# A change to a kernel

A Trainium2 kernel in raw Bass. Each change is traced through the code before it is run; then its result is given, and at the end why.

## The inputs

From the reference program:

~~~python
D_MODEL = 1024
BATCH = 1
SEQ = 512
DEPTH = 1
BLOCK = 128
EPS = 1e-6
MLA_HEADS = 8
MLA_NOPE = 64
MLA_ROPE = 32
MLA_V = 64
MLA_KV_RANK = 256
ROPE_THETA = 10000.0
DIL_PATTERNS = ((128, 1), (512, 4), (2048, 16))
N_DIL_GROUPS = 3
DIL_HEADS = 8
DIL_HEAD_DIM = 64
N_EXPERT_GROUPS = 4
EXPERTS_PER_GROUP = 8
N_EXPERTS = N_EXPERT_GROUPS * EXPERTS_PER_GROUP
TOP_K_EXPERT = 2
D_FF_EXPERT = 256
MLA_Q_COLS = MLA_HEADS * (MLA_NOPE + MLA_ROPE)
DIL_COLS = 3 * N_DIL_GROUPS * DIL_HEADS * DIL_HEAD_DIM
GATE_COLS = 2 * D_MODEL
IN_COLS = MLA_Q_COLS + MLA_KV_RANK + MLA_ROPE + DIL_COLS + GATE_COLS
DEPTH_2 = 2
HEAD_DIM = 64
MOBA_HEADS = 8
SB_HEADS = 8
MOBA_WIDTH = MOBA_HEADS * HEAD_DIM
SB_WIDTH = SB_HEADS * HEAD_DIM
ATTN_IN = 3 * (MOBA_WIDTH + SB_WIDTH)
ATTN_OUT = MOBA_WIDTH + SB_WIDTH
MOBA_BLOCK = 256
MOBA_TOPK = 3
MOBA_Q_CHUNK = 32
SB_Q_BLOCK = 128
ROPE_THETA_2 = 500000.0
ROPE_DIMS = HEAD_DIM // 4
GDN_HEADS = 8
GDN_HEAD_DIM = 128
GDN_CONV = 4
def setup_inputs(seed=0):
    out = dict(first_inputs(seed))
    for name, value in second_inputs(seed + 1).items():
        if name != "x":
            out[name + "_2"] = value
    return out
def setup_inputs(seed=0):
    import zlib
    import numpy as np
    out = dict(_drawn_inputs(seed))
    spreads = {}
    factors = {'norm_attn': 4.388,
     'b_gate': 8.0,
     'norm_ckv': 5.895,
     'q_norm_mla': 8.0,
     'k_norm_mla': 8.0,
     'q_norm_dil': 8.0,
     'k_norm_dil': 5.146,
     'b_router_group': 59.16,
     'b_router_expert': 21.522,
     'norm_mix_g_2': 3.19,
     'norm_ffn_g_2': 13.592,
     'gdn_norm_g_2': 26.694,
     'norm_ffn': 5.57}
    for name, (base, spread) in spreads.items():
        noise = np.random.default_rng([zlib.crc32(name.encode()), seed]).standard_normal(out[name].shape)
        drawn = base * np.exp(spread * noise) if base else spread * noise
        out[name] = jnp.asarray(drawn.astype(out[name].dtype))
    for name, factor in factors.items():
        out[name] = (out[name] * factor).astype(out[name].dtype)
    return out
~~~

## The kernel

This version passes the check below. Parts that the changes do not touch are left out, as marked.

~~~python
from contextlib import ExitStack
import numpy as np
import concourse.bass as bass
from concourse import mybir
F32 = mybir.dt.float32
F32R = mybir.dt.float32r
I32 = mybir.dt.int32
U32 = mybir.dt.uint32
ALU = mybir.AluOpType
ACT = mybir.ActivationFunctionType
AX = mybir.AxisListType
P = 128
S = 512
NT = S // P
D = 1024
KD = D // P
# ... lines 17 to 20 left out
GROUPS, DIL_H, HD = 3, 8, 64
# ... lines 22 to 30 left out
H = 8
# ... lines 32 to 43 left out
C_GATE = C_DIL + 3 * GROUPS * DIL_H * HD
def constants():
    r = np.arange(P)
    part, col = r[:, None], r[None, :]
# ... lines 48 to 55 left out
    same = (part - col) % (DIL[2] // STRIDE) == 0
# ... lines 57 to 85 left out
    at, n, out = {}, 0, []
    for name, a in parts.items():
        a = np.asarray(a, np.float32)
        at[name] = (n, a.shape[1])
# ... lines 90 to 93 left out
    out, at = {}, 0
# ... lines 95 to 101 left out
ROWS = offsets([("qmla", MLA_D), ("kmla", MLA_D), ("b_rg", N_GRP), ("b_re", NE), ("a_log", H), ("dt_bias", H)])
class Count:
    def __init__(self, k, engine, name):
        self.k, self.engine, self.n, self.base = k, engine, 0, 0
        self.sem = k.semaphore(name)
        k.counts.append(self)
    def one(self):
        self.n += 1
        self.k.recent[self.engine] = (self.sem, self.n)
        return self.sem, 1
    def at(self, i):
        return self.sem, self.base + i
    def last(self):
        return self.sem, self.n
class Chunk:
    def __init__(self, slot, kt, n, src):
        self.slot, self.src, self.kt = slot, src, kt
# ... lines 119 to 128 left out
class Weights:
    def __init__(self, slots):
        self.slots = slots
    def plan(self, w, c0, n, kt=KD, k0=0):
        slot = self.slots.pop(0)
        self.slots.append(slot)
        return Chunk(slot, kt, n, w[k0 * P:(k0 + kt) * P, c0:c0 + n].rearrange("(k p) n -> p k n", p=P))
class Unit:
    def __init__(self, k, i, chunk):
        self.i, self.chunk, self.kt = i, chunk, chunk.kt
        self.hi, self.lo = k.splits[i % len(k.splits)]
class Block:
    def __init__(self, k, i, chunk, k0, n):
        self.i, self.chunk, self.k0, self.kt, self.n = i, chunk, k0, chunk.kt, n
        self.hi, self.lo = (t[:, 0:chunk.kt * n].rearrange("p (k n) -> p k n", n=n) for t in k.wide[i % 3])
class Kernel:
    def __init__(self, nc, ctx, io, at):
        self.nc, self.ctx, self.io, self.at_ = nc, ctx, io, at
# ... lines 147 to 150 left out
        self.shifted = Count(self, "ACT", "shifted")
# ... lines 152 to 154 left out
        self.hi = Count(self, "ACT", "hi")
# ... lines 156 to 158 left out
        self.padded_pool = Count(self, "POOL", "padded_pool")
# ... lines 160 to 170 left out
        self.pool_lo = Count(self, "POOL", "pool_lo")
        self.pool_units = 0
        self.scaled = Count(self, "DVE", "scaled")
# ... lines 174 to 179 left out
        self.evacuated = Count(self, "DVE", "evacuated")
        self.lo = Count(self, "DVE", "lo")
        self.merged = Count(self, "DVE", "merged")
        self.added = Count(self, "DVE", "added")
# ... lines 184 to 195 left out
        self.weighed = Count(self, "PE", "weighed")
        self.finished = Count(self, "PE", "finished")
        self.product = Count(self, "PE", "product")
# ... lines 199 to 205 left out
        self.bank = [ctx.enter_context(nc.psum_tensor(f"bank{i}", [P, 512], F32)) for i in range(8)]
        self.weight_slots = [Slot(self.sb(f"weights{i}", [P, 2048]), self.semaphore(f"weights{i}_in"))
                             for i in range(4)]
        self.weights = Weights(list(self.weight_slots))
        self.scr = [self.sb(f"scratch{i}", [P, 512]) for i in range(13)]
        self.xT = self.sb("xT", [P, KD, S])
        self.mod = self.sb("mod", [P, 2, 6, KD])
# ... lines 213 to 230 left out
    def meet(self):
        nc = self.nc
        for engine in (nc.tensor, nc.scalar, nc.vector, nc.gpsimd):
            for name in ("PE", "ACT", "DVE", "POOL"):
                if name in self.recent:
                    engine.wait_ge(*self.recent[name])
        self.next_stage()
    def pair(self, name, n):
        return self.sb(name + "_hi", [P, n, S], F32R), self.sb(name + "_lo", [P, n, S], F32R)
    def split_area(self, n):
        self.splits = [(self.sb(f"w_hi{i}", [P, KD, P], F32R), self.sb(f"w_lo{i}", [P, KD, P], F32R))
                       for i in range(n)]
    def const(self, name, rows=P):
        a, n = self.at_[name]
        first = self.at_["dist0"][0]
# ... lines 246 to 254 left out
    both = (k.mixed[:, row:row + 4, :].rearrange("p a t -> p (a t)"), k.arena[:, 0:4 * S])
# ... lines 256 to 259 left out
def load_weights_sp(k, chunks):
    sp = k.nc.sync
    for ch in chunks:
        for mark in ch.prev.freed:
            sp.wait_ge(*mark)
        sp.dma_start(ch.w, ch.src).then_inc(ch.slot.sem, 16)
def split_hi_act(k, u):
    act = k.nc.scalar
    act.wait_ge(*u.chunk.ready)
    if u.i >= len(k.splits):
        act.wait_ge(*k.product.at(u.i - len(k.splits) + 1))
    act.copy(u.hi[:, 0:u.kt, :], u.chunk.w).then_inc(*k.hi.one())
def split_lo_dve(k, u):
    dve = k.nc.vector
    dve.wait_ge(*k.hi.at(u.i + 1))
    dve.tensor_tensor(u.lo[:, 0:u.kt, :], u.chunk.w, u.hi[:, 0:u.kt, :].bitcast(F32), ALU.subtract
                      ).then_inc(*k.lo.one())
    u.chunk.freed = [k.lo.last()]
def split_lo_pool(k, u):
    pool = k.nc.gpsimd
    pool.wait_ge(*k.hi.at(u.i + 1))
    pool.tensor_tensor(u.lo[:, 0:u.kt, :], u.chunk.w, u.hi[:, 0:u.kt, :].bitcast(F32), ALU.subtract
                       ).then_inc(*k.pool_lo.one())
    u.chunk.freed = [k.pool_lo.last()]
# ... lines 284 to 287 left out
def plan_blocks(k, w, c0, n, first=0):
# ... lines 289 to 309 left out
    pe, (hi, lo), r = k.nc.tensor, k.h, b.k0 + kk
# ... lines 311 to 317 left out
    for kk in range(b.kt):
        mm = block_rows_pe(k, b, kk, bank, tokens, b.k0 + kk == KD - 1)
# ... lines 320 to 327 left out
        for kk in range(b.kt):
# ... lines 329 to 348 left out
    for kk in range(KD):
        pe.wait_ge(*k.h_hi.at(kk + 1))
        for x, bank in ((u, banks[0]), (v, banks[1])):
# ... lines 352 to 356 left out
        for x, bank in ((u, banks[0]), (v, banks[1])):
# ... lines 358 to 362 left out
    for kk in range(KD):
# ... lines 364 to 368 left out
    for kk in range(KD):
        pe.matmul(bank[:], u.lo[:, kk, :], act[0][:, kk, :], start=False, stop=False)
    for kk in range(KD):
        pe.wait_ge(*k.scaled.at(kk + 1))
        mm = pe.matmul(bank[:], u.hi[:, kk, :], act[1][:, kk, :], start=False, stop=kk == KD - 1)
    mm.then_inc(*k.product.one())
def split_product_pe(k, u, act, bank, first=True, last=True, rows=None):
    pe = k.nc.tensor
    pe.wait_ge(*low_mark(k, u))
    for kk in range(u.kt):
# ... lines 379 to 382 left out
        mm = pe.matmul(bank[:], u.lo[:, kk, :], act[0][:, kk, :], start=False, stop=last and kk == u.kt - 1)
# ... lines 384 to 387 left out
    for kk in range(KD):
# ... lines 389 to 398 left out
    for kk in groups:
# ... lines 400 to 415 left out
def fold_act(k, j, first=0):
    act = k.nc.scalar
    if j == KD - 1:
        root_table_act(k)
    act.wait_ge(*k.added.at(first + j + 1))
    if j >= 3:
        act.wait_ge(*k.folded.at(j - 2))
    act.activation(k.scr[10 if j == 0 else 11 + j % 2][:], k.xT[:, j, :], ACT.Square).then_inc(*k.squared.one())
def fold_pool(k):
    pool = k.nc.gpsimd
    for j in range(1, KD - 1):
        pool.wait_ge(*k.squared.at(j + 1))
        if j > 1:
            pool.wait_ge(*k.folded.at(j - 1))
        pool.tensor_tensor(k.scr[10][:], k.scr[10][:], k.scr[11 + j % 2][:], ALU.add).then_inc(*k.folded.one())
def fold_end_dve(k):
    dve = k.nc.vector
    dve.wait_ge(*k.squared.at(KD))
    dve.wait_ge(*k.folded.at(KD - 2))
    dve.tensor_tensor(k.scr[10][:], k.scr[10][:], k.scr[11 + (KD - 1) % 2][:], ALU.add).then_inc(*k.totalled.one())
def fill_pe(k, bank, n):
    for _ in range(n):
        k.nc.tensor.matmul(bank[:, 0:2 * P], k.const("ident"), k.consts[:, 0:2 * P], start=True, stop=True)
def norm_sum_pe(k):
    for i in range(NT):
        mm = k.nc.tensor.matmul(k.bank[3][:, i:i + 1], k.scr[10][:, i * P:(i + 1) * P], k.const("ones")[:, 0:1],
                                start=True, stop=True)
# ... lines 443 to 448 left out
        mm = pe.matmul(k.bank[7][:, i * P:(i + 1) * P], k.roots[:, i:i + 1].to_broadcast([P, P]), k.const("ident"),
                       start=True, stop=True)
# ... lines 451 to 459 left out
def norm_shift_act(k, shift, split):
    act = k.nc.scalar
    for kk in range(KD):
        act.wait_ge(*k.h_rows.at(kk + 1))
        if shift is None:
            act.copy(split[0][:, kk, :], k.scr[5 + kk % 4][:]).then_inc(*k.h_hi.one())
# ... lines 466 to 475 left out
    for kk in range(KD + 1):
# ... lines 477 to 576 left out
def heads_attention_pe(k, jobs):
    pe = k.nc.tensor
    for s in range(len(jobs) + 7):
# ... lines 580 to 595 left out
        if 0 <= t < len(jobs) and t % 2 == 1:
# ... lines 597 to 600 left out
            if a == 0 and i >= 2:
                pe.wait_ge(*k.evacuated.at(i - 1))
# ... lines 603 to 606 left out
            mm.then_inc(*k.weighed.one())
        t = s - 4
        if 0 <= t < len(jobs) and jobs[t].h == H - 1:
            i = jobs[t].tile
            pe.wait_ge(*k.inverted.at(i + 1))
            if i >= 1:
                pe.wait_ge(*k.mixed_in.at(i))
            for h in range(H):
# ... lines 615 to 621 stand in the diff
            j = jobs[s]
            act.wait_ge(*k.maxed.at(s + 1))
            if s >= 4:
                act.wait_ge(*k.turned.at(s - 3))
            act.activation(k.scr[s % 4][:, 0:j.n], k.bank[s % 3][:, 0:j.n], ACT.Exp, bias=j.negmax, scale=-1.0,
                           accum_out=j.den).then_inc(*k.exped.one())
        t = s - 2
        if 0 <= t < len(jobs) and t % 2 == 1:
            act.wait_ge(*k.turned.at(t + 1))
            if t >= 4:
                act.wait_ge(*k.weighed.at(t // 2 - 1))
            act.copy(k.scr[4 + t % 4][:, 0:jobs[t].n], k.bank[3 + t % 2][:, 0:jobs[t].n]
                     ).then_inc(*k.act_copied.one())
        t = s - 5
        if 0 <= t < len(jobs) and jobs[t].h == H - 1:
            i = jobs[t].tile
            act.wait_ge(*k.finished.at(i + 1))
# ... lines 639 to 645 stand in the diff
            j = jobs[s]
            bank = k.bank[s % 3][:, 0:j.n]
            dve.wait_ge(*k.scored.at(s + 1))
            dve.tensor_tensor_reduce(out=bank, in0=bank, in1=j.mask[:, S - j.n:S], scale=-j.scale, scalar=-NEG,
                                     op0=ALU.add, op1=ALU.min, accum_out=j.negmax).then_inc(*k.maxed.one())
        t = s - 2
        if 0 <= t < len(jobs) and t % 2 == 0:
            dve.wait_ge(*k.turned.at(t + 1))
            if t >= 4:
                dve.wait_ge(*k.weighed.at(t // 2 - 1))
            dve.tensor_copy(k.scr[4 + t % 4][:, 0:jobs[t].n], k.bank[3 + t % 2][:, 0:jobs[t].n]
                            ).then_inc(*k.dve_copied.one())
        if 0 <= t < len(jobs) and jobs[t].h == H - 1:
            i = jobs[t].tile
            dve.wait_ge(*k.exped.at(t + 1))
            dve.reciprocal(k.den[:, i, :], k.den[:, i, :]).then_inc(*k.inverted.one())
        t = s - 5
        if 0 <= t < len(jobs) and jobs[t].h == H - 1:
            i = jobs[t].tile
            dve.wait_ge(*k.weighed.at(t // 2 + 1))
            dve.wait_ge(*k.mixed_in.at(i + 1))
# ... lines 667 to 672 stand in the diff
        if s < len(jobs):
            j = jobs[s]
# ... lines 675 to 690 left out
        if 0 <= t < len(jobs):
# ... lines 692 to 694 left out
            if j.h == 0 and j.tile >= 2:
                pe.wait_ge(*k.evacuated.at(j.tile - 1))
            for b, v in enumerate(j.values):
                mm = pe.matmul(bank[:, j.h * HD:(j.h + 1) * HD], k.scr[4 + t % 4][:, b * P:(b + 1) * P], v,
                               start=b == 0, stop=b == len(j.values) - 1)
            mm.then_inc(*k.weighed.one())
def attention_act(k, jobs, blocks):
    act = k.nc.scalar
    for s in range(len(jobs) + 7):
# ... lines 704 to 714 left out
        if 0 <= t < len(jobs) and t % 2 == 1:
            act.wait_ge(*k.turned.at(t + 1))
            if t >= 4:
                act.wait_ge(*k.weighed.at(t - 3))
            act.copy(k.scr[4 + t % 4][:, 0:jobs[t].n], k.bank[3 + t % 2][:, 0:jobs[t].n]
                     ).then_inc(*k.act_copied.one())
def attention_dve(k, jobs, out):
    dve = k.nc.vector
    for s in range(len(jobs) + 7):
# ... lines 724 to 731 left out
        if 0 <= t < len(jobs) and t % 2 == 0:
            dve.wait_ge(*k.turned.at(t + 1))
            if t >= 4:
                dve.wait_ge(*k.weighed.at(t - 3))
# ... lines 736 to 738 left out
        if 0 <= t < len(jobs) and jobs[t].h == H - 1:
            i = jobs[t].tile
            dve.wait_ge(*k.weighed.at(t + 1))
            if i == 0:
                dve.wait_ge(*k.mod_turned.last())
            dve.tensor_copy(out[:, i, :], k.bank[5 + i % 2][:]).then_inc(*k.evacuated.one())
# ... lines 745 to 790 left out
    for kk in range(KD // 2, KD):
# ... lines 792 to 806 left out
    for kk in range(1, KD):
# ... lines 808 to 821 left out
        mm = pe.matmul(k.bank[7][:, p.c * n + j:p.c * n + j + 1], acc[:, j * P:(j + 1) * P],
                       k.const("ones")[:, 0:1], start=True, stop=True)
# ... lines 824 to 836 left out
def setup_sp(k):
    nc, io = k.nc, k.io
    for kk in range(KD):
        nc.sync.dma_start(k.xT[:, kk, :], io["xT"][kk * P:(kk + 1) * P, :]).then_inc(k.x_in[kk], 16)
    nc.sync.dma_start(k.consts[:], io["consts"][:, 0:k.at_["dist0"][0]]).then_inc(k.consts_in, 16)
def setup_late_sp(k):
    nc, io = k.nc, k.io
    first = k.at_["dist0"][0]
# ... lines 845 to 850 left out
def setup_pool(k):
    pool, io = k.nc.gpsimd, k.io
    pool.dma_start(k.cols[:], io["cols"]).then_inc(k.parameters_in, 16)
    pool.dma_start(k.rows[:], io["rows"].partition_broadcast(P)).then_inc(k.parameters_in, 16)
    pool.dma_start(k.pos[:], io["positions"]).then_inc(k.parameters_in, 16)
# ... lines 856 to 898 left out
    k.mixed = k.sb("mixed", [P, KD, S])
# ... lines 900 to 964 left out
def dilated_project_act(k, g, blocks, queries, kt, v):
    act = k.nc.scalar
    for t in range(48 + 1):
# ... lines 968 to 979 left out
        if n is not None and n < 8:
            part, i = n // 4, n % 4
# ... lines 982 to 1011 left out
def dilated(k, plans, after):
    queries = padded_tiles(k, 2)
    kt, v = (k.arena[:, j * 4 * S:(j + 1) * 4 * S].rearrange("p (a t) -> p a t", a=4) for j in (1, 2))
# ... lines 1015 to 1025 left out
    for g in range(GROUPS):
        blocks = plans[g]
# ... lines 1028 to 1036 left out
        load_weights_sp(k, [b.chunk for b in blocks[0 if g else 4:]])
# ... lines 1038 to 1041 left out
        jobs = []
        for i in range(NT):
            lo = i - 1 if g == 0 and i > 0 else i
# ... lines 1045 to 1075 left out
        mm = pe.transpose(k.bank[3][0:DIL_H, i * P:(i + 1) * P], coef[:, i * DIL_H:(i + 1) * DIL_H], k.const("ident"))
# ... lines 1077 to 1079 left out
        at = (2 * NT + i) * DIL_H
        mm = pe.matmul(k.bank[2][:, at:at + DIL_H], t8[:, 2, i * P:(i + 1) * P], eye, start=True, stop=True)
# ... lines 1082 to 1091 left out
        bank = k.bank[(0, 1, 3, 4)[i]]
# ... lines 1093 to 1110 left out
def combine_dve(k, outs, t8, e, coef):
    dve = k.nc.vector
    n = NT * DIL_H
    low, part = k.scr[11][:, 0:n], k.scr[12][:, 0:GROUPS * n]
# ... lines 1115 to 1267 left out
    ch.freed = [k.projected.last()]
# ... lines 1269 to 1344 left out
    for kk in range(KD):
# ... lines 1346 to 1348 left out
    q, kt = (k.arena[:, j * 8 * S:(j + 1) * 8 * S].rearrange("p (a t) -> p a t", a=8) for j in range(2))
# ... lines 1350 to 1358 left out
    load_weights_sp(k, [b.chunk for b in blocks + latent] + [up])
# ... lines 1360 to 1368 left out
    jobs = [Job(i, h, q[0:MLA_D, h, i * P:(i + 1) * P], kt[0:MLA_D, h, 0:(i + 1) * P],
                MLA_D ** -0.5, [v[:, b, h * HD:(h + 1) * HD] for b in range(i + 1)], k.negmax_t[:, i, h:h + 1],
                k.den[:, i, h:h + 1], mask=k.scr[10])
            for i in range(NT) for h in range(H)]
# ... lines 1373 to 1377 left out
def open_scores(k):
    k.open_area()
    k.arena = k.sb("arena", [P, 24 * S])
    wide = k.sb("wide", [P, 6, 1024], F32R)
    k.wide = [(wide[:, 2 * i, :], wide[:, 2 * i + 1, :]) for i in range(3)]
# ... lines 1383 to 1386 left out
    for kk in range(KD):
# ... lines 1388 to 1390 left out
    for kk in range(KD):
# ... lines 1392 to 1394 left out
def add_residual_dve(k, bank, j, gate):
    dve = k.nc.vector
    x = k.xT[:, j, :]
    if gate is None:
        dve.tensor_tensor(x, bank[:], x, ALU.add).then_inc(*k.added.one())
    else:
        dve.scalar_tensor_tensor(out=x, in0=bank[:], scalar=gate(j), in1=x, op0=ALU.mult, op1=ALU.add
                                 ).then_inc(*k.added.one())
def merge_pe(k, units, plain, h, merged):
    pe = k.nc.tensor
    for j in range(KD):
        for n in range(2):
# ... lines 1407 to 1410 left out
            ch = plain[2 * j + n]
# ... lines 1412 to 1469 left out
def merge(k, back):
# ... lines 1471 to 1473 left out
    units, plain = [], []
    order = []
    for j in range(KD):
        for n in range(2):
            ch = k.weights.plan(k.io["w_in"], C_GATE + n * D + j * P, P)
# ... lines 1479 to 1481 left out
    for j in range(KD):
        ch = k.weights.plan(k.io["w_out"], j * P, P)
# ... lines 1484 to 1521 left out
def project_mixed(k, w, gate):
    k.open_area()
    k.split_area(4)
    mixed = k.pair("mixed", KD)
    units = [Unit(k, j, k.weights.plan(w, j * P, P)) for j in range(KD)]
    project_pe(k, units, mixed)
    project_act(k, units, mixed)
    project_dve(k, units, mixed, gate)
    fold_pool(k)
    load_weights_sp(k, [u.chunk for u in units])
    k.close_area()
class Step:
    def __init__(self, pair, j, slot, units, wait_out):
        self.pair, self.j, self.slot, self.units, self.wait_out = pair, j, slot, units, wait_out
# ... lines 1536 to 1538 left out
    for s, st in enumerate(steps):
# ... lines 1540 to 1609 left out
def swiglu(k, layer, gain, shift):
    w_in, w_out = k.io["ffn_w_in_2"][layer], k.io["ffn_w_out_2"][layer]
# ... lines 1612 to 1623 left out
    for k0 in range(0, KH, per):
        kt = min(per, KH - k0)
# ... lines 1626 to 1677 left out
    for kk in range(KD):
        mm = pe.matmul(k.bank[3][0:nl, :], k.router[:, kk, :], k.hT[:, kk, :], start=kk == 0, stop=kk == KD - 1)
# ... lines 1680 to 1682 left out
        mm = pe.transpose(k.bank[4][:, i * nl:(i + 1) * nl], k.scr[8][0:nl, i * P:(i + 1) * P],
                          k.const("ident", nl)[:, 0:nl])
# ... lines 1685 to 1691 left out
        mm = pe.matmul(tally[0:NE, 0:1], r.both[:, i, :], k.const("ones")[:, 0:1], start=i == 0, stop=i == NT - 1)
    mm.then_inc(*k.scored.one())
    pe.wait_ge(*k.reduced.at(1))
    before = k.const("before", NE)[:, 0:NE]
# ... lines 1696 to 1705 left out
        mm = pe.matmul(k.bank[7][:, 0:NPAIR], r.in_slot[:, n, :], r.in_tile[:, n, :], start=n == 0, stop=n == 2 * NT - 1)
# ... lines 1707 to 1713 left out
def router_dve(k, r):
# ... lines 1715 to 1720 left out
    first = ROWS["b_rg"][0]
# ... lines 1722 to 1778 left out
    first, later = tmp[:, 0, :], tmp[:, 1, :]
# ... lines 1780 to 2035 left out
def collect_dve(k, r, pairs):
    dve = k.nc.vector
    for i in range(NT + 1):
# ... lines 2039 to 2043 left out
        if i >= 1:
            j = i - 1
            for half in range(2):
                x = k.xT[:, 4 * half:4 * half + 4, j * P:(j + 1) * P]
                dve.wait_ge(*k.turned.at(2 * j + half + 1))
                dve.tensor_tensor(x, x, collect_bank(k, j, half)[:].rearrange("p (a t) -> p a t", a=4), ALU.add
                                  ).then_inc(*k.added.one())
def collect_bank(k, i, half):
    return k.bank[4 * (i % 2) + half]
def collect_act(k, r, pairs):
    act = k.nc.scalar
    root_table_act(k)
    for i in range(NT + 1):
# ... lines 2057 to 2060 left out
        for n in range(2 * (i - 1), 2 * i) if i else ():
            act.wait_ge(*k.added.at(n + 1))
# ... lines 2063 to 2076 left out
def collect_pe(k, pairs):
    pe = k.nc.tensor
    for i in range(NT):
        pe.wait_ge(*k.merged.at(i + 1))
        for half in range(2):
            if i >= 2:
                pe.wait_ge(*k.added.at(2 * (i - 2) + half + 1))
# ... lines 2084 to 2090 left out
def open_moe(k):
# ... lines 2092 to 2103 left out
    k.nc.sync.dma_start(k.routes.slot_row, k.io["consts"][:, a:a + P]).then_inc(k.slot_in, 16)
# ... lines 2105 to 2144 left out
def groups_project_pe(k, blocks, wide):
# ... lines 2146 to 2159 left out
    for m, b in enumerate(wide):
        pe.wait_ge(*b.ready)
        pe.wait_ge(*k.shifted.at(2 * NT + m + 1))
# ... lines 2163 to 2169 left out
def groups_project_act(k, blocks, va, qb, kb, vb):
    act = k.nc.scalar
    for t in range(64 + 32 + 1):
# ... lines 2173 to 2175 left out
        if n is not None:
            act.wait_ge(*k.projected.at(n + 1))
            if n < 8:
                if n >= 4:
                    act.wait_ge(*k.turned.at(n - 3))
                act.copy(k.scr[n % 4][:], k.bank[n][:]).then_inc(*k.shifted.one())
            else:
                act.copy((va, vb)[n // 4 - 2][:, n % 4, :], k.bank[n % 8][:]).then_inc(*k.shifted.one())
        if t > 64 and t % 4 == 0:
            m = t // 4 - 17
            act.wait_ge(*k.projected.at(16 + m + 1))
            act.activation((qb, kb)[m // 4][:, m % 4, :], k.bank[m][:], ACT.Copy, scale=1.0 if m < 4 else HD ** -0.5
                           ).then_inc(*k.shifted.one())
def groups_project_pool(k):
    half = ROPE2 // 2
    for t in range(8):
        k.nc.gpsimd.wait_ge(*k.shifted.at(t + 1))
        n3 = heads_of(k.scr[t % 4][:], H)
        rope_pool(k, t, n3[:, :, 0:half], n3[:, :, half:2 * half], k.cos2[:, t % 4, :], k.sin2[:, t % 4, :], H, half)
def groups_project_dve(k, blocks, queries, ka):
    dve = k.nc.vector
    for t in range(88):
# ... lines 2198 to 2200 left out
        if n is not None and n < 8:
            dve.wait_ge(*k.turned.at(n + 1))
            src = k.bank[n][:].rearrange("p (a t) -> p a t", a=4)
            if n < 4:
                rows, heads = EVEN
                dve.wait_ge(*k.padded_pool.last())
# ... lines 2207 to 2211 left out
def plan_groups(k):
    w_in = k.io["attn_w_in_2"]
    blocks = [b for n, part in enumerate(TOKEN_PARTS) for b in plan_blocks(k, w_in, part * 512, 512, first=4 * n)]
    wide = [Block(k, 16 + 4 * n + m, k.weights.plan(w_in, part * 512 + m * P, P), 0, P)
            for n, part in enumerate((3, 4)) for m in range(4)]
    return blocks, wide
def groups_project(k, blocks, wide, queries, ka, va, qb, kb, vb):
    groups_project_act(k, blocks + wide, va, qb, kb, vb)
    groups_project_dve(k, blocks + wide, queries, ka)
    groups_project_pe(k, blocks, wide)
    groups_project_pool(k)
# ... lines 2223 to 2231 stand in the diff
    pool.memset(padded[0:HD, 3:H:2, :], 0.0).then_inc(*k.padded_pool.one())
    pool.memset(padded[HD:P, 2:H:2, :], 0.0).then_inc(*k.padded_pool.one())
    pool.tensor_copy(padded[0:HD, 2:H:2, :], q[0:HD, 1:4, :]).then_inc(*k.padded_pool.one())
    pool.tensor_copy(padded[HD:P, 3:H:2, :], q[HD:P, 1:4, :]).then_inc(*k.padded_pool.one())
# ... lines 2236 to 2239 left out
class Stick:
    def __init__(self, k, padded, kb, vb):
        self.padded, self.kb, self.vb = padded, kb, vb
# ... lines 2243 to 2247 left out
    def weights(self, a, i):
# ... lines 2249 to 2260 left out
def stick_scores_pe(k, st, p, b):
# ... lines 2262 to 2266 left out
    if b == 2:
        mm = pe.matmul(bank[:].rearrange("p (a n) -> p a n", a=2), keys(2), st.padded[:, 2 * p:2 * p + 2, 2 * P:S],
                       start=True, stop=True)
    elif b > 2:
        mm = pe.matmul(bank[:], keys(0), st.padded[:, 2 * p + b - 3, :], start=True, stop=True)
    else:
        pe.matmul(bank[:, 3 * P:S], keys(3), st.padded[:, 2 * p + b, 3 * P:S], start=True, stop=True)
        mm = pe.matmul(bank[:, 0:3 * P], keys(1), st.padded[:, 2 * p + b, P:S], start=False, stop=True,
# ... lines 2275 to 2290 left out
                       stop=True, skip_group_check=True)
    mm.then_inc(*k.turned.one())
# ... lines 2293 to 2300 stand in the diff
        for a in range(2):
            h = 2 * p + a
# ... lines 2303 to 2309 stand in the diff
    pe.wait_ge(*k.padded_act.at(2))
    for b in STICK:
# ... lines 2312 to 2317 stand in the diff
                pe.wait_ge(*k.padded_pool.at(5))
            if n >= 2:
                for f in following[n - 2:n - 1]:
                    stick_scores_pe(k, st, p + 1, f)
# ... lines 2322 to 2329 stand in the diff
            act.wait_ge(*k.weighed.at(p))
        act.activation(st.w[b][:], st.bank[b][:], ACT.Exp).then_inc(*k.act_copied.one())
    def powers_act(p, b):
        act.wait_ge(*k.maxed.at(stick_place(p, b)))
        act.activation(st.u[b], st.u[b], ACT.Exp).then_inc(*k.exped.one())
    for p in range(H // 2 + 1):
        for n in range(7):
            if p >= 1 and n < 5:
                weights_act(p - 1, STICK[n])
            if p < H // 2 and n >= 2:
                powers_act(p, STICK[n - 2])
        if p < H // 2:
# ... lines 2342 to 2349 stand in the diff
            if p >= 1:
# ... lines 2351 to 2358 stand in the diff
            dve.scalar_tensor_tensor(out=u, in0=st.bank[b][:], scalar=0.0, in1=u, op0=ALU.max, op1=ALU.add
                                     ).then_inc(*k.dve_step.one())
            dve.wait_ge(*k.dve_step.last())
            dve.tensor_tensor(diagonal(b, u), diagonal(b, u), over_blocks(b, k.const("before")), ALU.mult
                              ).then_inc(*k.reduced.one())
            if b == 1:
                second = st.u[2].rearrange("p (a n) -> p a n", a=2)
                dve.wait_ge(*k.reduced.at(7 * p + SUMS["mask1"]))
                dve.tensor_tensor(second[:, :, P:2 * P], second[:, :, P:2 * P], st.both[:, :, 3 * P:S], ALU.add
                                  ).then_inc(*k.reduced.one())
# ... lines 2369 to 2389 stand in the diff
    for memory in (k.mixed[:, 4:8, :], k.arena[:, 0:4 * S]):
        k.nc.gpsimd.memset(memory, 0.0).then_inc(*k.padded_pool.one())
    groups_project(k, blocks, wide, queries, ka, va, qb, kb, vb)
    jobs = [Job(i, h, queries[i][:, h, :], ka[:, h // 2, 0:(i + 1) * P],
                HD ** -0.5, [va[:, b, h * HD:(h + 1) * HD] for b in range(i + 1)], k.negmax_t[:, i, h:h + 1],
# ... lines 2395 to 2411 stand in the diff
def block(s, hh):
    return s[:, hh * P:(hh + 1) * P]
class Gates:
# ... lines 2415 to 2424 left out
def gates_pe(k, gt, h):
    pe = k.nc.tensor
    bank = k.bank[6]
    pe.wait_ge(*k.scaled.at(1))
    for kk in range(KD):
        for term, (a, b) in enumerate(((0, 0), (0, 1), (1, 0))):
# ... lines 2431 to 2440 left out
    pe.wait_ge(*k.added.at(1))
# ... lines 2442 to 2445 left out
def gates_act(k, gt, ch):
    act = k.nc.scalar
    step = k.act_step
    act.wait_ge(*ch.ready)
    act.copy(gt.ab[0][:], ch.w).then_inc(*k.gained.one())
    yield
    act.wait_ge(*k.projected.at(1))
    act.copy(k.scr[9][0:2 * H, :], k.bank[6][0:2 * H, :]).then_inc(*k.mixed_in.one())
# ... lines 2454 to 2467 left out
def gates_dve(k, gt, ch):
# ... lines 2469 to 2471 left out
    dve.tensor_tensor(gt.ab[1][:], ch.w, gt.ab[0][:].bitcast(F32), ALU.subtract).then_inc(*k.scaled.one())
# ... lines 2473 to 2484 left out
    dve.scalar_tensor_tensor(out=gt.g, in0=gt.x[:, :, 0:H], scalar=-1.0, in1=over(k.row["a_log"]), op0=ALU.mult,
                             op1=ALU.mult).then_inc(*k.added.one())
# ... lines 2487 to 2495 left out
def channels_pe(k, units, h, hg, other):
    pe = k.nc.tensor
    for s in range(NCH + 4):
        if s < NCH:
            if s >= 4:
                pe.wait_ge(*k.evacuated.at(s - 3))
# ... lines 2502 to 2533 left out
def channels_act(k, units, gt, tok, hg, other):
# ... lines 2535 to 2538 left out
    for s in range(NCH + 4):
        n = s
        if n < NCH:
            acc = k.scr[n % 6]
            part, hh = n // HG, n % HG
            act.wait_ge(*k.evacuated.at(n + 1))
            if part == 2:
                act.activation(acc[:], acc[:], ACT.Silu).then_inc(*k.rooted.one())
            else:
                act.activation(k.heads[part][:, hh, :], acc[:], ACT.Silu).then_inc(*k.rooted.one())
                act.wait_ge(*k.rooted.at(n + 1))
                act.activation(acc[:], k.heads[part][:, hh, :], ACT.Square).then_inc(*k.squared.one())
# ... lines 2551 to 2560 left out
def channels_dve(k, units, gt, hg, other):
# ... lines 2562 to 2565 left out
    for n in range(NCH):
# ... lines 2567 to 2569 left out
        dve.wait_ge(*k.product.at(n + 1))
# ... lines 2571 to 2594 left out
def lengths_act(k, gt):
    act = k.nc.scalar
    act.wait_ge(*k.summed.at(2 * HG))
    act.activation(flat(gt.ln), k.bank[7][:, 0:NT * HG], ACT.Ln, bias=k.eps[:, 0:1]).then_inc(*k.shifted.one())
# ... lines 2599 to 2631 left out
    def at(self, i, event):
        return self.c.at(i // 2 * len(self.events) + self.events.index(event) + 1)
# ... lines 2634 to 2866 left out
def end_dve(k, t, state):
# ... lines 2868 to 2870 left out
    for cc in range(2):
# ... lines 2872 to 2874 left out
        dve.tensor_tensor(t.u[rows, :], t.u[rows, :], t.c[rows, :], ALU.subtract).then_inc(*t.end.dve.done(i, f"v{cc}"))
# ... lines 2876 to 2885 left out
def begin_pool(k, t):
# ... lines 2887 to 2892 left out
    pool.wait_ge(*t.begin.pe.at(i, "qb"))
# ... lines 2894 to 2912 left out
LEVEL_ROUNDS = (range(4, 16), range(5, 17), range(15, 27), range(16, 28))
END_ROUNDS = ((16, 17, 18, 19, 20), (17, 21, 22, 23, 24), (26, 27, 28, 29, 30), (27, 31, 32, 33, 34))
def in_turn(begins, levels, ends):
    plan = [(levels[0], LEVEL_ROUNDS[0]), (levels[2], LEVEL_ROUNDS[2]), (ends[0], END_ROUNDS[0]),
# ... lines 2917 to 2949 left out
def gated_act(k, units, rows):
    act = k.nc.scalar
    for n in range(H):
        if n >= 4:
            act.wait_ge(*k.summed.at(n - 3))
        act.activation(k.scr[n % 4][:], k.mixed[:, n, :], ACT.Square).then_inc(*k.squared.one())
        for u in units[n // 2:n // 2 + 1] if n % 2 and n < 6 else ():
            split_hi_act(k, u)
    act.wait_ge(*k.scaled.at(1))
    act.activation(rows[0:8, :], rows[0:8, :], ACT.Sqrt).then_inc(*k.act_step.one())
    for n in range(H):
        act.wait_ge(*k.product.at(n + 1))
# ... lines 2962 to 2966 left out
def gated_dve(k, units, rows):
# ... lines 2968 to 2973 left out
    dve.scalar_tensor_tensor(out=rows[0:8, :], in0=k.bank[7][0:8, :], scalar=1.0 / GD, in1=k.scr[11][0:8, :],
                             op0=ALU.mult, op1=ALU.add).then_inc(*k.scaled.one())
    dve.wait_ge(*k.act_step.last())
    dve.reciprocal(rows[0:8, :], rows[0:8, :]).then_inc(*k.inverted.one())
    for n in range(H):
        o = k.mixed[:, n, :]
        dve.wait_ge(*k.projected.at(n + 1))
        dve.scalar_tensor_tensor(out=o, in0=o, scalar=k.col["gdn_norm"], in1=k.bank[3 + n % 3][:], op0=ALU.mult,
                                 op1=ALU.mult).then_inc(*k.evacuated.one())
        dve.wait_ge(*k.rooted.at(n + 1))
        dve.wait_ge(*k.evacuated.at(n + 1))
# ... lines 2985 to 2987 left out
def delta_net(k, gain, shift):
# ... lines 2989 to 3021 left out
    units = [Unit(k, n, k.weights.plan(w_in, (3 * H + n) * P, P)) for n in range(H)]
# ... lines 3023 to 3025 left out
    load_weights_sp(k, [u.chunk for u in units])
# ... lines 3027 to 3034 left out
def build(nc, io, at, out):
    with ExitStack() as ctx:
        k = Kernel(nc, ctx, io, at)
        k.h2_dram = nc.dram_tensor("h2_dram", [S, D], F32).ap()
        k.y_dram = nc.dram_tensor("y_dram", [NPAIR * P, D], F32).ap()
        mod = lambda layer, part: (lambda kk: k.mod[:, layer, part, kk:kk + 1])
        setup(k)
        w_in = io["w_in"]
        plans = [[b for part in range(3)
                  for b in plan_blocks(k, w_in, C_DIL + (part * GROUPS + g) * DIL_H * HD, DIL_H * HD, first=4 * part)]
                 for g in range(GROUPS)]
        query = [b for half in range(2)
                 for b in plan_blocks(k, w_in, C_MLAQ + half * 4 * MLA_D, 4 * MLA_D, first=4 * half)]
        latent = plan_blocks(k, w_in, C_CKV, KV_RANK + ROPE, first=8)
        load_weights_sp(k, [b.chunk for b in plans[0][:4]])
# ... lines 3050 to 3059 left out
        k.open_area()
        k.h, k.mixed = k.pair("h", KD), k.sb("mixed", [P, KD, S])
# ... lines 3062 to 3070 stand in the diff
        k.mixed = k.sb("mixed", [P, KD, S])
        delta_net(k, mod(1, 1), mod(1, 0))
        project_mixed(k, io["gdn_w_out_2"], mod(1, 2))
        k.close_area()
        swiglu(k, 1, mod(1, 4), mod(1, 3))
# ... lines 3076 to 3081 left out
def kernel(**inputs):
# ... lines 3083 to 3105 left out
    for name in ("w_in", "w_ukv", "w_o_mla", "w_o_dil", "w_out", "w_router_group", "w_router_expert", "w_gate",
                 "w_up", "w_down", "attn_w_in_2", "attn_w_out_2", "gdn_w_in_2", "gdn_w_out_2"):
# ... lines 3108 to 3111 left out
    io = {n: nc.dram_tensor(n, v.shape, mybir.dt.from_np(v.dtype), kind="ExternalInput").ap()
          for n, v in arrays.items()}
    out = nc.dram_tensor("outT", [D, S], F32, kind="ExternalOutput").ap()
    build(nc, io, at, out)
    got = run_bass_kernel_spmd(nc, [arrays], core_ids=[0]).results[0]["outT"]
    return np.ascontiguousarray(got.T).reshape(1, S, D)
~~~

## The check

Each version is built for the chip and then run in the instruction-level simulator with its race detector on. The run must end, and the outputs must be finite and agree with the reference within bounds. A version can fail by a data race, a semaphore race, a deadlock, NaN or inf, wrong values, a read of memory that it has not written, or a refusal by the build. The simulator fills memory that was never written with NaN and refuses most reads of bytes that still belong to an earlier tile. The race detector takes semaphore waits and drains, with what follows from them, as order. Queue order serves between TensorE's matmuls and transposes, except in the row-tile case below; on another engine it does not order a compute instruction's write after an earlier compute instruction's read, whatever the distance. It also counts as data races, when nothing orders them, two engines on one PSUM bank and 32-partition quadrant, reads included; two matmuls from different row tiles of one tiling mode into one bank and quadrant; and two Pool instructions in which different Q7 cores both read or both write the same 16 partitions, the cores being counted from each operand's start partition. A wait on an engine's compute instruction covers its earlier compute instructions. Most reads of SBUF or PSUM bytes last written under another tensor's name are refused, padding included.

## Change 1, to the kernel above

~~~diff
--- before.py
+++ after.py
@@ -615,7 +615,14 @@
                 mm = pe.matmul(k.bank[7][h % 2 * HD:(h % 2 + 1) * HD, h // 2 * P:(h // 2 + 1) * P],
                                k.den[:, i, h:h + 1].to_broadcast([P, HD]), k.const("ident"), start=True, stop=True)
             mm.then_inc(*k.finished.one())
-def heads_attention_act(k, jobs):
+def split_tile_act(k, pair, i):
+    at = slice(i * P, (i + 1) * P)
+    k.nc.scalar.copy(pair[0][:, 0:4, at], k.mixed[:, 0:4, at]).then_inc(*k.shifted.one())
+def split_tile_dve(k, pair, i):
+    at = slice(i * P, (i + 1) * P)
+    k.nc.vector.tensor_tensor(pair[1][:, 0:4, at], k.mixed[:, 0:4, at], pair[0][:, 0:4, at].bitcast(F32), ALU.subtract
+                              ).then_inc(*k.scaled.one())
+def heads_attention_act(k, jobs, pair=None):
     act = k.nc.scalar
     for s in range(len(jobs) + 7):
         if s < len(jobs):
@@ -639,7 +646,11 @@
             if i >= 2:
                 act.wait_ge(*k.evacuated.at(i - 1))
             act.copy(k.scr[8 + i % 2][:], k.bank[7][:]).then_inc(*k.mixed_in.one())
-def heads_attention_dve(k, jobs, out):
+        t = s - 7
+        if pair and 0 <= t < len(jobs) and jobs[t].h == H - 1 and jobs[t].tile < NT - 1:
+            act.wait_ge(*k.evacuated.at(jobs[t].tile + 1))
+            split_tile_act(k, pair, jobs[t].tile)
+def heads_attention_dve(k, jobs, out, pair=None):
     dve = k.nc.vector
     for s in range(len(jobs) + 7):
         if s < len(jobs):
@@ -667,6 +678,10 @@
             dve.tensor_tensor(out[:, :, i * P:(i + 1) * P], k.bank[5 + i % 2][:].rearrange("p (a t) -> p a t", a=4),
                               k.scr[8 + i % 2][:].rearrange("p (a t) -> p a t", a=4), ALU.mult
                               ).then_inc(*k.evacuated.one())
+        t = s - 9
+        if pair and 0 <= t < len(jobs) and jobs[t].h == H - 1 and jobs[t].tile < NT - 1:
+            dve.wait_ge(*k.shifted.at(jobs[t].tile + 1))
+            split_tile_dve(k, pair, jobs[t].tile)
 def attention_pe(k, jobs, pieces):
     pe = k.nc.tensor
     for s in range(len(jobs) + 7):
@@ -2223,9 +2238,13 @@
     causal_pool(k)
     load_weights_sp(k, [b.chunk for b in blocks + wide])
     k.meet()
-def pad_queries(k, q, padded):
+def pad_queries(k, q, padded, units):
     pool, act, dve = k.nc.gpsimd, k.nc.scalar, k.nc.vector
     pool.memset(padded[0:HD, 1, :], 0.0).then_inc(*k.padded_pool.one())
+    pool.wait_ge(*k.padded_pool.last())
+    for u in units[0:2]:
+        split_lo_pool(k, u)
+    pool.wait_ge(*k.pool_lo.last())
     dve.memset(padded[HD:P, 0, :], 0.0).then_inc(*k.padded_dve.one())
     act.copy(padded[0:HD, 0, :], q[0:HD, 0, :]).then_inc(*k.padded_act.one())
     act.copy(padded[HD:P, 1, :], q[HD:P, 0, :]).then_inc(*k.padded_act.one())
@@ -2293,8 +2312,7 @@
 def stick_weigh_pe(k, st, p):
     pe = k.nc.tensor
     out = k.bank[5 + p % 2]
-    if p >= 2:
-        pe.wait_ge(*k.evacuated.at(p - 1))
+    pe.wait_ge(*k.added.at(2 * p + 2))
     for b in STICK:
         pe.wait_ge(*k.bounded.at(stick_place(p, b)))
     for i in range(NT):
@@ -2303,7 +2321,48 @@
             mm = pe.matmul(out[a * HD:(a + 1) * HD, i * P:S], st.vb[:, i, h * HD:(h + 1) * HD], st.weights(a, i),
                            start=i == 0, stop=i == NT - 1, skip_group_check=True)
     mm.then_inc(*k.weighed.one())
-def stick_pe(k, st):
+def half_low(k, u):
+    return k.pool_lo.at(u.i + 1) if u.i < KD else k.lo.at(u.i - KD + 1)
+def half_product_pe(k, u, act, first, bank):
+    pe = k.nc.tensor
+    pe.wait_ge(*half_low(k, u))
+    for kk in range(4):
+        pe.matmul(bank[:], u.hi[:, kk, :], act[0][:, first + kk, :], start=kk == 0, stop=False)
+        pe.matmul(bank[:], u.hi[:, kk, :], act[1][:, first + kk, :], start=False, stop=False)
+        mm = pe.matmul(bank[:], u.lo[:, kk, :], act[0][:, first + kk, :], start=False, stop=kk == 3)
+    mm.then_inc(*k.product.one())
+def early_bank(k, j):
+    return k.bank[7] if j % 2 == 0 else k.bank[5 + j // 2 % 2]
+def early_rows_pe(k, units, pair, g):
+    pe = k.nc.tensor
+    if g == 0:
+        pe.wait_ge(*k.scaled.at(1))
+    else:
+        pe.wait_ge(*k.added.at(2 * g - 1))
+    half_product_pe(k, units[2 * g], pair, 0, early_bank(k, 2 * g))
+    if g >= 2:
+        pe.wait_ge(*k.scaled.at(g))
+    half_product_pe(k, units[2 * g + 1], pair, 0, early_bank(k, 2 * g + 1))
+def late_rows_pe(k, units, pair):
+    pe = k.nc.tensor
+    for part in ((0, 1, 2), (3,)):
+        for j in range(2):
+            u, bank = units[KD + j], k.bank[j]
+            if part[0] == 0:
+                pe.wait_ge(*half_low(k, u))
+            for kk in part:
+                pe.wait_ge(*k.scaled.at(2 + kk))
+                pe.matmul(bank[:], u.hi[:, kk, :], pair[0][:, 4 + kk, :], start=kk == 0, stop=False)
+                pe.matmul(bank[:], u.hi[:, kk, :], pair[1][:, 4 + kk, :], start=False, stop=False)
+                mm = pe.matmul(bank[:], u.lo[:, kk, :], pair[0][:, 4 + kk, :], start=False, stop=kk == 3)
+            if part[-1] == 3:
+                mm.then_inc(*k.product.one())
+    for j in range(2, KD):
+        if j >= 4:
+            pe.wait_ge(*k.added.at(KD + j - 3))
+        half_product_pe(k, units[KD + j], pair, 4, k.bank[j % 4])
+    fill_pe(k, k.bank[4], 4)
+def stick_pe(k, st, units, pair):
     pe = k.nc.tensor
     pe.wait_ge(*k.padded_pool.at(1))
     pe.wait_ge(*k.padded_dve.at(1))
@@ -2312,6 +2371,7 @@
         stick_scores_pe(k, st, 0, b)
     for p in range(H // 2):
         following = list(STICK) if p + 1 < H // 2 else []
+        early_rows_pe(k, units, pair, p)
         for n, b in enumerate(STICK):
             stick_sums_pe(k, st, p, b)
             if p == 0 and n == 2:
@@ -2322,8 +2382,15 @@
         for f in following[3:]:
             stick_scores_pe(k, st, p + 1, f)
         stick_weigh_pe(k, st, p)
-def stick_act(k, st):
+    late_rows_pe(k, units, pair)
+def stick_act(k, st, units, pair):
     act = k.nc.scalar
+    split_tile_act(k, pair, NT - 1)
+    for u in units[0:2]:
+        split_hi_act(k, u)
+    def out_act(p):
+        act.wait_ge(*k.weighed.at(p + 1))
+        act.copy(pair[0][:, 4 + p, :], k.bank[5 + p % 2][:]).then_inc(*k.shifted.one())
     def weights_act(p, b):
         act.wait_ge(*k.turned.at(stick_place(p, b)))
         if p >= 1:
@@ -2342,8 +2409,19 @@
             for b in STICK:
                 act.wait_ge(*k.exped.at(stick_place(p, b)))
                 act.activation(st.u[b], st.u[b], ACT.Ln, bias=1.0).then_inc(*k.rooted.one())
-def stick_dve(k, st):
-    dve = k.nc.vector
+            if p >= 1:
+                out_act(p - 1)
+            for u in units[2 * p + 2:2 * p + 4] if p < 3 else units[KD:KD + 4]:
+                split_hi_act(k, u)
+    out_act(H // 2 - 1)
+    for j in range(KD):
+        for u in units[KD + 4 + j:KD + 5 + j]:
+            split_hi_act(k, u)
+        fold_act(k, j, KD)
+def stick_dve(k, st, units, pair, gate):
+    dve = k.nc.vector
+    dve.wait_ge(*k.shifted.at(1))
+    split_tile_dve(k, pair, NT - 1)
     for p in range(H // 2):
         for b in STICK:
             dve.wait_ge(*k.scored.at(stick_place(p, b)))
@@ -2351,8 +2429,6 @@
                 dve.wait_ge(*k.turned.at(stick_place(p - 1, {2: 1, 0: 3, 1: 4, 3: 3, 4: 4}[b])))
             dve.tensor_scalar(st.u[b].bitcast(I32), st.bank[b][:].bitcast(I32), SIGN, None, ALU.bitwise_or
                               ).then_inc(*k.maxed.one())
-        if p >= 1:
-            stick_out_dve(k, p - 1)
         for b in STICK:
             u = st.u[b]
             dve.wait_ge(*k.rooted.at(stick_place(p, b)))
@@ -2369,21 +2445,38 @@
                 dve.wait_ge(*k.reduced.at(7 * p + SUMS["later2"]))
                 dve.tensor_tensor(st.both[:, :, P:3 * P], st.both[:, :, P:3 * P], second, ALU.add
                                   ).then_inc(*k.reduced.one())
-    stick_out_dve(k, H // 2 - 1)
-def stick_out_dve(k, p):
-    dve = k.nc.vector
-    dve.wait_ge(*k.weighed.at(p + 1))
-    dve.tensor_copy(k.mixed[:, 4 + p, :], k.bank[5 + p % 2][:]).then_inc(*k.evacuated.one())
-def stick_pool(k, st):
+        if p >= 1:
+            stick_out_dve(k, pair, p - 1)
+        for j in (2 * p, 2 * p + 1):
+            dve.wait_ge(*k.product.at(j + 1))
+            add_residual_dve(k, early_bank(k, j), j, gate)
+    for u in units[KD:KD + 4]:
+        split_lo_dve(k, u)
+    stick_out_dve(k, pair, H // 2 - 1)
+    for j in range(KD):
+        for u in units[KD + 4 + j:KD + 5 + j]:
+            split_lo_dve(k, u)
+        dve.wait_ge(*k.product.at(KD + j + 1))
+        add_residual_dve(k, k.bank[j % 4], j, gate)
+    fold_end_dve(k)
+def stick_out_dve(k, pair, p):
+    dve = k.nc.vector
+    dve.wait_ge(*k.shifted.at(p + 2))
+    dve.tensor_tensor(pair[1][:, 4 + p, :], k.bank[5 + p % 2][:], pair[0][:, 4 + p, :].bitcast(F32), ALU.subtract
+                      ).then_inc(*k.scaled.one())
+def stick_pool(k, st, units):
     pool = k.nc.gpsimd
     pool.wait_ge(*k.padded_pool.last())
     for p in range(H // 2):
+        for u in units[2 * p + 2:2 * p + 4] if p < 3 else ():
+            split_lo_pool(k, u)
         for b in STICK:
             pool.wait_ge(*k.act_copied.at(stick_place(p, b)))
             w = diagonal(b, st.w[b][:])
             pool.affine_select(w, w, [[0, 1 if b > 2 else 2], [1, P]], ALU.is_gt, 0.0, base=0, channel_multiplier=-1
                                ).then_inc(*k.bounded.one())
-def head_groups(k, blocks, wide):
+def head_groups(k, blocks, wide, w_out, gate):
+    chunks = [k.weights.plan(w_out, j * P, P, kt=4, k0=k0) for k0 in (0, 4) for j in range(KD)]
     ka, va, qb, kb, vb = (k.arena[:, j * 4 * S:(j + 1) * 4 * S].rearrange("p (a t) -> p a t", a=4)
                           for j in range(1, 6))
     queries = padded_tiles(k, 4)
@@ -2395,17 +2488,21 @@
                 k.den[:, i, h:h + 1], mask=k.scr[10])
             for i in range(NT) for h in range(H)]
     heads_attention_pe(k, jobs)
-    heads_attention_act(k, jobs)
-    heads_attention_dve(k, jobs, k.mixed[:, 0:4, :])
+    heads_attention_act(k, jobs, k.h)
+    heads_attention_dve(k, jobs, k.mixed[:, 0:4, :], k.h)
     k.meet()
+    k.splits = [tuple(t[:, a * 512:(a + 1) * 512].rearrange("p (k n) -> p k n", k=4) for t in k.wide[m])
+                for m in range(3) for a in range(2)]
+    units = [Unit(k, n, ch) for n, ch in enumerate(chunks)]
     padded = k.arena[:, 4 * S:12 * S].rearrange("p (h t) -> p h t", h=H)
-    pad_queries(k, qb, padded)
+    pad_queries(k, qb, padded, units)
     st = Stick(k, padded, kb, vb)
-    stick_pe(k, st)
-    stick_act(k, st)
-    stick_dve(k, st)
-    stick_pool(k, st)
-    k.meet()
+    stick_pe(k, st, units, k.h)
+    stick_act(k, st, units, k.h)
+    stick_dve(k, st, units, k.h, gate)
+    stick_pool(k, st, units)
+    fold_pool(k)
+    load_weights_sp(k, chunks)
 HG = 4
 def grouped(a):
     return a.rearrange("p (h t) -> p h t", h=HG)
@@ -3062,9 +3159,8 @@
         open_scores(k)
         blocks, wide = plan_groups(k)
         block_norm(k, mod(0, 1), mod(0, 0), blocks)
-        head_groups(k, blocks, wide)
+        head_groups(k, blocks, wide, io["attn_w_out_2"], mod(0, 2))
         close_scores(k)
-        project_mixed(k, io["attn_w_out_2"], mod(0, 2))
         k.close_area()
         swiglu(k, 0, mod(0, 4), mod(0, 3))
         k.open_area()
~~~

### Trace

1. Hunks in order.
- New `split_tile_act` and `split_tile_dve` split `k.mixed[:, 0:4, tile]` into `pair`, counting `shifted` and `scaled`.
- The heads loops call them for tiles 0 to 2, at `t = s - 7` and `t = s - 9`.
- `pad_queries` gets two Pool low splits.
- `stick_weigh_pe` now waits on `added.at(2 * p + 2)`.
- New `early_rows_pe` uses banks 7, 5 and 6; `late_rows_pe` uses banks 0 to 3; fills go to bank 4.
- `stick_act`, `stick_dve` and `stick_pool` take over splits, stick outputs, residual adds and folds.
- `head_groups` plans 16 chunks with kt=4, carves six splits from `k.wide`, and drops its last meet.
- `build` drops `project_mixed`.

2. Heads loops, with 32 jobs and s = 0..38. Tile 0 ends at t=7. DVE increments `evacuated` at s=12, ACT splits at s=14 waiting `evacuated.at(1)`, and DVE subtracts at s=16 waiting `shifted.at(1)`. Tile 2 (t=23) falls at s=30 and s=32, both below 39. Each wait points to an earlier round, so there is no cycle. The projections that read `k.h` end with `k.meet()`, so ACT's write to it is ordered. The later meet waits on ACT's last `mixed_in` and DVE's last `evacuated`, which come after the last `shifted` and `scaled` and so cover tiles 0 to 2.

3. Tile 3 and the counts after the meet. ACT's `split_tile_act(k, pair, NT - 1)` is shifted 1 and DVE's part is scaled 1. `out_act(p)` gives shifted p+2, which `stick_out_dve` waits for; that call gives scaled p+2. `early_rows_pe` at g=0 waits `scaled.at(1)`. `late_rows_pe` waits `scaled.at(2 + kk)` for row 4+kk, so kk=3 waits for 5, the output of p=3. The counts agree.

4. Splits. Each `k.wide` half is 1024 wide, giving two [P,4,128] views, so six pairs in all. Does unit i overwrite unit i-6 too soon? `split_hi_act` waits `product.at(i - 5)`. PE had waited that unit's low part, so Pool or DVE had also finished reading its high part. Product order is 0..7, then 8 and 9 (increments in part `(3,)`, j=0 then j=1), then 10..15, which matches the index. ACT issues `hi` as 0,1 | 2,3 | 4,5 | 6,7 | 8..11 | 12..15. Pool lows are 0..7 and DVE lows 8..15, matching `half_low`. Closed.

5. Loads. The 16 chunks are planned and loaded in one order over four slots. Chunk 4 waits for chunk 0's `freed`, a `pool_lo` mark set before `load_weights_sp(k, chunks)` is traced; chunk 12 waits for chunk 8's `lo` mark. Pool or DVE waited on `hi`, so ACT's read is covered. A slot semaphore cannot be advanced for a later chunk before the earlier one is consumed. Row ranges for k0=0 and 4 are 0:512 and 512:1024.

6. Pool cores. The first memset starts at partition 0 and is followed by a wait. The splits cover 0..127 with core k on its native 16. Later `padded[HD:P, ...]` instructions start at 64, so core 0 serves 64..79 where the splits used core 4. Could both write unordered? `pool.wait_ge(*k.pool_lo.last())` stands between, and `stick_pool` opens with `padded_pool.last()` before units 2 and 3. The Trainium skill (GPSIMD reference) says Pool order is no barrier between cores and a semaphore wait is; both sides have one.

7. Banks 5, 6 and 7.
- g=0: unit 0 goes to bank 7, unit 1 to 5; adds 1 and 2; weigh(0) into bank 5 waits `added.at(2)`.
- g=1: unit 2 waits `added.at(1)`, the previous bank 7 reader; unit 3 goes to bank 6, first used since the meet.
- g=2: unit 4 waits `added.at(3)`; unit 5 reuses bank 5 after `scaled.at(2)`, which is `stick_out_dve(0)`, itself after ACT's shifted 2.
- g=3: `added.at(5)`, and `scaled.at(3)` for bank 6. weigh(3) waits `added.at(8)`.
ACT and DVE reads of one output bank are ordered by `shifted`. The PSUM page's rule of guarding by bank and quadrant is kept. The bank list of `Stick` is left out; the code names `st.bank[b]` for b = 0..4.

8. Late banks. Banks 0 to 3 carried stick values. weigh(3) waits every `bounded` of p=3, each following `act_copied`, ACT's last read of `st.bank[b]`. DVE's read of that bank precedes the sums. For j>=4 the wait `added.at(KD + j - 3)` is the add of j-4. Closed.

9. Deadlock over p.
- p=0: ACT splits 0,1, runs powers and Ln, then splits 2,3. Pool frees PE for `early_rows_pe(0)`. DVE's adds wait product 1,2, issued before the sums.
- p=1: DVE reaches `stick_out_dve(0)` after its reductions. It needs ACT's `out_act(0)`, after Ln(1), which needs weigh(0), `bounded` of p=0 and added 2. None needs DVE's later work. Pool's splits 4,5 need ACT after `out_act(0)`, and `early_rows_pe(2)` comes later.
- p=3: ACT's units 8..11 wait product 3..6. DVE's adds 7 and 8 wait product 7 and 8 from `early_rows_pe(3)`, before weigh(3).
- Tail: PE unit 8 needs lo 1, DVE's work before `stick_out_dve(3)`. Unit 12 needs lo 5 and added 9. ACT splits 12 before `fold_act(0)`; DVE splits 12 before waiting product 9. Unit 14 waits product 9; unit 15 waits product 10. No cycle.

10. Residual adds. Row j is written twice by DVE, and the Vector page warns that queue order is no protection for a read after a write. The second add waits `product.at(KD + j + 1)`, and PE passed `added.at(8)` in weigh(3) before it, so the chain orders them. The gate multiplies both halves and the sum is unchanged. `fold_act` with first=KD waits `added.at(9 + j)`, the second add. `scr[10..12]` are first written after added 9, later than every stick read.

11. Operand legality. `stick_out_dve` has one PSUM input and one SBUF input. Pool touches only SBUF. ACT, DVE and Pool write the F32R pairs, and PE reads high and low with matching types.

12. Does removing the last meet expose the next stage? ACT and DVE end behind added 16, hence product 16, so all late reads of `k.h` and `k.wide` are done before ACT's last fold and before `fold_end_dve`. Uncounted fills read only constants and write bank 4 ahead of later PE work. `close_scores`, `swiglu`'s opening and the norm's counts are left out. The one remaining exposure is a norm reusing a counter that stick has advanced, such as `rooted`, with no new base; no printed line shows it. `project_mixed` also ended with folds and no `k.meet()` of its own, followed by `k.close_area()`.

13. Weighing. No printed line gives a fault. The riskiest new access is PE's unit 5 overwriting bank 5 after the first stick output; `pe.wait_ge(*k.scaled.at(g))` closes it. The unseen start of the next norm keeps some doubt. The forecast is that the version will pass.

Verdict before the run: it passes the check (chance of passing: 77 in 100).

### Result

The version passed the check. It also gave the right result on a Trainium2 chip.

## Why change 1 passed

A near version failed with a data race:

~~~text
RaceCondition: Serialization hazard (Pool instruction with Q7 core 4 writing SBUF partitions 64-79 then Pool instruction with Q7 core 0 writing SBUF partitions 64-79): the earlier instruction is Pool instruction #378 and engine Pool is only synchronized with Pool instructions through #375 when the current instruction issues; two Q7 cores both reading, or both writing, the same 16 SBUF partitions at the same time can corrupt data and hang the Pool engine (seen on trn2 hardware). Make the Pool engine wait for the earlier instruction's completion before it issues the current one.
Earlier instruction:
[cut]
~~~

From that version to this one:

~~~diff
--- before.py
+++ after.py
@@ -2242,6 +2242,8 @@
     pool, act, dve = k.nc.gpsimd, k.nc.scalar, k.nc.vector
     pool.memset(padded[0:HD, 1, :], 0.0).then_inc(*k.padded_pool.one())
+    pool.wait_ge(*k.padded_pool.last())
     for u in units[0:2]:
         split_lo_pool(k, u)
+    pool.wait_ge(*k.pool_lo.last())
     dve.memset(padded[HD:P, 0, :], 0.0).then_inc(*k.padded_dve.one())
     act.copy(padded[0:HD, 0, :], q[0:HD, 0, :]).then_inc(*k.padded_act.one())
~~~

The weak point is `pad_queries`. Each `split_lo_pool` instruction covers partitions 0 to 127 from start 0, so Q7 core 4 writes 64-79. The following `pool.memset(padded[HD:P, 2:H:2, :], 0.0)` and the copy into `padded[HD:P, 3:H:2, :]` start at 64, so core 0 writes 64-79. The buffers differ, but the partitions are the same.

The rule comes from the task's check and from the message: two cores writing the same 16 partitions need the earlier instruction's completion. The GPSIMD page supports the ordering part, since consecutive Pool instructions are no barrier between cores.

`pool.wait_ge(*k.pool_lo.last())` supplies that completion before the start-64 work. Without the two added waits, the near version fails with "core 4 writing SBUF partitions 64-79 then ... core 0 writing" them. The message names no source line; the pair is likely the second split (#378) and the start-64 memset. The other added wait, on `padded_pool.last()`, separates the first memset from the splits. Both start at partition 0 and use the same core map, so by the code it is not what this message needs; a version with only one of the waits was not run.

In `stick_pool`, `pool.wait_ge(*k.padded_pool.last())` protects the opposite order.

The trace in hindsight. Step 6 decided it: it names core 4 against core 0 on 64..79 and quotes the wait that separates them, the pair in the near version's message. The closing step instead ranks PE's reuse of bank 5 as the riskiest access; that path is closed by `scaled.at(2)` at g=2, as step 7 says. The numbers recount: splits at s=14 and s=16, `product.at(i - 5)`, `added.at(9)` for bank 0's reuse. Steps 7, 8 and 10 lean on the left-out bank list and scratch use of the stick code, and step 12 on the left-out start of the next norm. The pass settles step 12's doubt about a reused counter for this build, and the chip run gave the right result.

To carry over. When full-height Pool work is inserted next to Pool instructions that start at partition 64, list which Q7 core, counted from each operand's start, touches each 16 partitions, and check for a completion wait or an explicit drain wherever two different cores both read or both write the same 16, even where the buffers differ.
